# A change to a kernel

A Trainium2 kernel in raw Bass. Each change is traced through the code before it is run; then its result is given, and at the end why.

## The inputs

From the reference program:

~~~python
D_MODEL = 1024
BATCH = 1
SEQ = 512
DEPTH = 2
D_MIX = D_MODEL
D_CONV = D_MIX // 4
D_LRU = D_MIX // 4
D_ATTN = D_MIX // 2
CONV_KERNEL = 31
LRU_HEADS = 4
LRU_HEAD_DIM = D_LRU // LRU_HEADS
LRU_CONV = 4
LRU_C = 8.0
HEAD_DIM = 64
N_Q_HEADS = D_ATTN // HEAD_DIM
N_KV_HEADS = 2
GQA_REP = N_Q_HEADS // N_KV_HEADS
KV_DIM = N_KV_HEADS * HEAD_DIM
WINDOW = 128
BLOCK = 128
REL_BUCKETS = 32
REL_MAX_DIST = 128
D_FF = 2816
ALPHA = (2.0 * DEPTH) ** 0.25
BETA = (8.0 * DEPTH) ** -0.25
LN_EPS = 1e-5
D_IN = 2 * D_CONV + 2 * D_LRU + D_ATTN + 2 * KV_DIM
DEPTH_2 = 1
CTX_LEN = 256
GRID_W = 64
CHUNK = 128
ROWS_PER_CHUNK = CHUNK // GRID_W
EPS = 1e-6
SSD_HEAD_DIM = 64
SSD_HEADS = D_MODEL // SSD_HEAD_DIM
SSD_WIDTH = SSD_HEADS * SSD_HEAD_DIM
SSD_GROUPS = 4
SSD_STATE = 128
SSD_CONV = 3
DT_MIN = 0.001
DT_MAX = 0.1
GN = SSD_GROUPS * SSD_STATE
N_XBC = SSD_WIDTH + 2 * GN
N_SCAN = N_XBC + 2 * SSD_HEADS
MLP_WIDTH = D_MODEL
MLP_GROUP_DIM = 128
N_EXPERTS = 16
def setup_inputs(seed=0):
    out = dict(first_inputs(seed))
    for name, value in second_inputs(seed + 1).items():
        if name != "x":
            out[name + "_2"] = value
    return out
def setup_inputs(seed=0):
    import zlib
    import numpy as np
    out = dict(_drawn_inputs(seed))
    spreads = {}
    factors = {'lru_bx': 8.0, 'attn_sinks': 6.59, 'c_ctx_2': 2.76, 'd_skip_2': 8.0}
    for name, (base, spread) in spreads.items():
        noise = np.random.default_rng([zlib.crc32(name.encode()), seed]).standard_normal(out[name].shape)
        drawn = base * np.exp(spread * noise) if base else spread * noise
        out[name] = __import__('jax').numpy.asarray(drawn.astype(out[name].dtype))
    for name, factor in factors.items():
        out[name] = (out[name] * factor).astype(out[name].dtype)
    return out
~~~

## The kernel

This version passes the check below. Parts that the changes do not touch are left out, as marked.

~~~python
import concourse.bass as bass
from concourse import mybir
from contextlib import ExitStack
import numpy as np
def first_block_program(nc, d, mem):
    f32 = mybir.dt.float32
    ALU, ACT, AX = mybir.AluOpType, mybir.ActivationFunctionType, mybir.AxisListType
    ALPHA = (2.0 * 2) ** 0.25
    L, KT, FT, T = 2, 8, 22, 512
    HEADS, WIN = 8, 128
    SLOTS, HT, HK = 4, T // 2, FT // 2
    ctx = ExitStack()
    with ctx:
        arena, psum, scratch = mem["arena"], mem["psum"], mem["scratch"]
        cursor = [0]
        def place(*shape):
            size = int(np.prod(shape))
# ... lines 18 to 25 left out
        def sem(name):
            return mem["sem"](name)
        xT = place(KT, T)
# ... lines 29 to 47 left out
        band = place(HEADS, 2 * WIN)
        acc = place(T)
# ... lines 50 to 59 left out
        hid_at = cursor[0]
# ... lines 61 to 79 left out
        rows = prob[0].rearrange("p a b -> p (a b)")[:, 0:768].rearrange("p (a b) -> p a b", b=128)
# ... lines 81 to 87 left out
        x_sum = r_flat.rearrange("p (c k h t) -> p c k h t", c=2, k=4, h=2)
# ... lines 89 to 92 left out
        oblocks = [arena[:, hid_at + 5 * HT * i:hid_at + 5 * HT * (i + 1)].rearrange("p (b t) -> p b t", t=HT)
# ... lines 94 to 98 left out
        def bank(b):
            return psum[:, b, :]
# ... lines 101 to 109 left out
        def words(at, *shape):
            size = int(np.prod(shape))
            v = arena[:, at:at + size]
            if len(shape) == 2:
                return v.rearrange("p (a b) -> p a b", b=shape[1])
            if len(shape) == 3:
                return v.rearrange("p (a b c) -> p a b c", b=shape[1], c=shape[2])
            return v
# ... lines 118 to 130 stand in the diff
            return (4, 2) if i % 2 else (0, 2)
        def four_slots(i):
            lo = 2 if i % 2 else 0
            return snaps[:, lo:lo + 4, :].rearrange("p s (i t) -> p s i t", t=128)
        def raw_of(at, i):
            slot = (at + 2 * i) % SLOTS
            base = ring_at + slot * 2048
# ... lines 138 to 145 stand in the diff
            return cur[:, c:c + 1]
        x_in, rows_in, more_rows, oh_in, sink_in, e_out, band_in = map(sem, (
            "x_in", "rows_in", "more_rows", "oh_in", "sink_in", "e_out", "band_in"))
        consts, x_tr, par_tr, par_ok, e_mm, e_ok, y_exp, y_in, lam_ok = map(sem, (
            "consts", "x_tr", "par_tr", "par_ok", "e_mm", "e_ok", "y_exp", "y_in", "lam_ok"))
        ada_in, ada_mm, ada_out, ada_rows_in, ada_tr, silu_ok, par2_ok = map(sem, (
            "ada_in", "ada_mm", "ada_out", "ada_rows_in", "ada_tr", "silu_ok", "par2_ok"))
# ... lines 153 to 158 stand in the diff
        cur_ready = sem("cur_ready")
        finer_ready, prod_done, snap_done, mult_done = map(sem, ("finer_ready", "prod_done", "snap_done", "mult_done"))
        acc_ready, centre_done, diff_ready, sq_ready, delta_done, delta_sq, var_done, small_var, std_ready = map(
            sem, ("acc_ready", "centre_done", "diff_ready", "sq_ready", "delta_done", "delta_sq",
                  "var_done", "small_var", "std_ready"))
        rstd_small, rstd_done, norm_ready = map(sem, ("rstd_small", "rstd_done", "norm_ready"))
        gw_ready, gw_used, xc_ready, gate_mm, gates_ready, decay_ready, m2_ready, mult_ready = map(
            sem, ("gw_ready", "gw_used", "xc_ready", "gate_mm", "gates_ready", "decay_ready",
                  "m2_ready", "mult_ready"))
        lru_ready = sem("lru_ready")
        half_done, acc2_ready, x_lo, tail_done = sem("half_done"), sem("acc2_ready"), sem("x_lo"), sem("tail_done")
        h_diff, h_delta, h_dsq, h_var, h_small, h_std, h_rstd, h_spread, h_norm = map(sem, (
            "h_diff", "h_delta", "h_dsq", "h_var", "h_small", "h_std", "h_rstd", "h_spread", "h_norm"))
        out_sums, y_sums, out_first, out_free, out_res = map(
            sem, ("out_sums", "y_sums", "out_first", "out_free", "out_res"))
        conv_ready, cmean_done, cdiff, csq, cvar_done, cstd, cnorm, y_act, y_dve = map(sem, (
            "conv_ready", "cmean_done", "cdiff", "csq", "cvar_done", "cstd", "cnorm", "y_act",
            "y_dve"))
        s_done, s_used, max_ready, exp_ready, prob_ready, tr_done, pt_ready, o_done, o_used = map(
            sem, ("s_done", "s_used", "max_ready", "exp_ready", "prob_ready", "tr_done",
                  "pt_ready", "o_done", "o_used"))
        UP, OUT, PAIRS, BF = HK, 14, 3, 7
        PARTS = ((0, 3), (3, 3), (6, 3), (9, 2))
        DOWN = 4 * len(PARTS)
        FFN_U, MIX_U = 2 * UP + DOWN, OUT + 1 + PAIRS + 2
        LAYER_U = 2 * FFN_U + MIX_U
        def ffn_at(f):
            return f // 2 * LAYER_U + f % 2 * (FFN_U + MIX_U)
# ... lines 187 to 199 left out
        def landed(g):
            return 16 * sum(loads_of(h) for h in range(g % SLOTS, g + 1, SLOTS))
# ... lines 202 to 211 left out
        def set_at(f, m):
            return 4 * ((m + (f == 2)) % 2)
# ... lines 214 to 224 left out
        def _(sp):
# ... lines 226 to 248 left out
            def ffn_loads(f):
                l, s, at = f // 2, f % 2, ffn_at(f)
# ... lines 251 to 258 left out
                with sp.Fori(1, UP // 2) as i:
                    for p in range(2):
                        pair(i * 2 + p, i * 4 + (at + 2 * p), at + 2 * p, True)
                pair(UP - 1, at + 2 * UP - 2, at + 2 * UP - 2, True)
                for u in range(DOWN):
                    g = at + 2 * UP + u
                    q, (k0, n) = u // 4, PARTS[u % 4]
# ... lines 266 to 272 left out
                    if u == 2:
                        ada_load(6 * f)
                    if u >= 4 and u % 2 == 0:
                        a = 6 * f + (u - 4) // 2
# ... lines 277 to 283 stand in the diff
                      .then_inc(band_in, 16)
            for l in range(L):
                ffn_loads(2 * l)
                if l:
# ... lines 288 to 334 left out
        def _(pool):
# ... lines 336 to 353 left out
            for l in range(1, L):
# ... lines 355 to 359 left out
                for name in ("conv_dw_b", "conv_ln_g", "conv_ln_b", "lru_conv_w", "lru_conv_b",
# ... lines 361 to 364 left out
                    pool.dma_start(rows[at:at + n, 2 * l, :], src).then_inc(more_rows, 16)
# ... lines 366 to 369 left out
            for name, n in (("c_2", 8), ("c_ctx_2", 8), ("ada_b_2", 48), ("norm1_w_2", 8), ("norm2_w_2", 8),
                            ("conv_b_2", 16), ("ssd_norm_w_2", 8), ("final_norm_w_2", 8)):
                v = d[name] if len(d[name].shape) == 1 else d[name][0]
                pool.dma_start(rows[at:at + n, 4, :], v.rearrange("(k p) -> k p", p=128)).then_inc(more_rows, 16)
# ... lines 374 to 376 left out
            def sum_tiles(l, n):
# ... lines 378 to 389 left out
                if n == 1:
# ... lines 391 to 393 left out
                    pool.tensor_tensor(acc, rT[:, 4, :], rT[:, 5, :], ALU.add).then_inc(acc2_ready, 1)
# ... lines 395 to 412 left out
        def _(pe):
            pe.sem_inc(set_free[0], 1)
# ... lines 415 to 443 left out
            def norm_stats(n):
# ... lines 445 to 457 left out
                pe.matmul(bank(at + 1), onesD, rT[:, 7, :], start=False, stop=True).then_inc(delta_done, 1)
# ... lines 459 to 512 left out
            def up_raw(f, m, k0, k1):
# ... lines 514 to 516 left out
                if k0 == 0:
                    pe.wait_ge(w_ready[slot], landed(g))
                    pe.wait_ge(set_free[m], f * 8 + 1)
# ... lines 520 to 526 left out
            def first_halves(l, h, j0, j1):
                for side in range(2):
                    g = mix_at(l) + side
                    if h == 0 and j0 == 0:
                        pe.wait_ge(w_ready[g % SLOTS], landed(g))
# ... lines 532 to 560 left out
            def up_rest(f, m, slot):
                b0 = set_at(f, m)
                wv, sv = w_blocks(slot, 4), w_sums(m, 4)
                pe.wait_ge(sums_ready, f * FFN_U + m + 1)
# ... lines 565 to 576 left out
            def ada_chunk(f, j):
# ... lines 578 to 582 left out
                pe.wait_ge(set_free[(q + 1) % 2], f * 8 + 7 + (q + 1) // 2)
# ... lines 584 to 588 left out
            def ada_columns():
                pe.wait_ge(ada_rows_in, 64 * 24)
                for h in range(2):
                    for g in range(4):
                        mm = pe.matmul(psum[:, set_at(3, 0) + 1, 48 * h:48 * h + 48],
# ... lines 594 to 597 left out
            def products(b0, wv, sv, k, right, first, last, sums_of=None, only=None):
# ... lines 599 to 602 left out
                for i, (b, c, w, x) in enumerate(left):
# ... lines 604 to 607 left out
                    mm = pe.matmul(psum[:, b0 + b, c:c + HT], w, right(x), start=(first and c == 0),
                                   stop=last, skip_group_check=True)
                return mm
            def fine_product(b0, w, extra, x, fine, first):
                w = w.rearrange("p f (d k c) -> p f d k c", d=2, c=128)
                extra = extra.rearrange("p s (k c) -> p s k c", c=128)
                for n in range(7):
                    for k in range(2):
                        left, right = ((w[:, 0, 1, k, :], x(2 + k, 0)), (extra[:, 1, k, :], fine[:, 2, k, :]),
                                       (w[:, 1, 1, k, :], fine[:, 3, k, :]), (extra[:, 0, k, :], fine[:, 0, k, :]),
                                       (w[:, 0, 0, k, :], x(k, 0)), (w[:, 1, 0, k, :], fine[:, 1, k, :]),
                                       (extra[:, 2, k, :], x(2 + k, 1)))[n]
# ... lines 620 to 667 stand in the diff
                for k in range(4):
                    if k_waits:
                        pe.wait_ge(x_ready, (0, 16, 24, 40)[f] + 2 * k + 2)
                    right = {B11: xT[:, k, 0:HT], B21: xT[:, k + 4, 0:HT], B22: xT[:, k + 4, HT:],
                             T1: x_sum[:, 0, k, 0, :], T3: x_sum[:, 0, k, 1, :],
                             T2: x_sum[:, 1, k, 0, :], T4: x_sum[:, 1, k, 1, :]}
# ... lines 674 to 677 left out
            def ffn(f):
                at = ffn_at(f)
                for m in range(2):
                    if f:
                        up_rest(f, m, (at + m) % SLOTS)
                        continue
# ... lines 684 to 690 stand in the diff
                    q, (k0, n) = u // 4, PARTS[u % 4]
                    pe.wait_ge(sums_ready, f * FFN_U + 2 * UP + u + 1)
                    if u % 4 == 0:
                        pe.wait_ge(set_free[q % 2], f * 8 + 7 + q // 2)
# ... lines 695 to 708 left out
                    for only in ((True, False) if q == 0 else (None,)):
                        if only is False:
                            pe.wait_ge(hid_ready, f * 4 + u + 1)
                        for k in range(n):
                            mm = products(set_at(f, q % 2), wv, sv, k, lambda b: hid[:, b, k0 + k, :],
# ... lines 714 to 743 left out
            def scores(l, n):
# ... lines 745 to 750 left out
                first = 0 if n else WIN
# ... lines 752 to 790 left out
            def mixer(l):
                def value_tile(t):
                    g = mix_at(l) + 11
                    if t == 0:
                        pe.wait_ge(w_ready[g % SLOTS], landed(g))
# ... lines 796 to 802 left out
                def unit(n, j0=0, j1=KT):
                    side, g = n % 2, mix_at(l) + n
                    if j0 == 0:
                        pe.wait_ge(w_ready[g % SLOTS], landed(g))
# ... lines 807 to 832 left out
                def out_first_part():
                    g = pair_at(l, 0)
                    pe.wait_ge(w_ready[g % SLOTS], landed(g))
# ... lines 836 to 861 left out
                def out_half(i, h):
                    g = tile_at(l, i)
                    if h == 0:
                        pe.wait_ge(w_ready[g % SLOTS], landed(g))
# ... lines 866 to 938 left out
        def _(act):
# ... lines 940 to 943 left out
            for l in range(1):
# ... lines 945 to 949 left out
                for name in ("conv_dw_b", "conv_ln_g", "conv_ln_b", "lru_conv_w", "lru_conv_b",
# ... lines 951 to 954 left out
                    act.dma_start(rows[at:at + n, 2 * l, :], src).then_inc(rows_in, 16)
# ... lines 956 to 960 left out
            for j, k in enumerate(NORM_ORDER):
                act.wait_ge(x_tr, j + 1)
                act.copy(xT[:, k, :], bank(6 + j % 2)).then_inc(x_ready, 1)
# ... lines 964 to 974 left out
            def norm(n, g):
                act.wait_ge(diff_ready, n * 4 + 4)
                for k in (6, 7):
                    act.activation(xT[:, k, :], rT[:, k, :], ACT.Square).then_inc(sq_ready, 1)
# ... lines 979 to 987 left out
            def half_norm(n, g):
                def squares(h):
# ... lines 990 to 993 left out
                    act.activation(xT[:, 6:8, half(h)], rT[:, 6:8, half(h)], ACT.Square).then_inc(sq_ready, 1)
# ... lines 995 to 1026 left out
            def ffn(f):
                at = ffn_at(f)
                def first_product(to, g, b0):
                    act.wait_ge(unit_done, g + 1)
                    act.copy(to, psum[:, b0, 0:HT]).then_inc(first_ready, 1)
                def snapshot(to, b0):
                    act.copy(snaps[:, to, :], psum[:, b0:b0 + 2, :].rearrange("p b c -> p (b c)")[:, 0:896])\
                       .then_inc(snap_done, 1)
                def silu(i):
                    if i:
                        act.wait_ge(set_free[(i + 1) % 2], f * 8 + 3 + (i - 1) // 2)
                    else:
                        act.wait_ge(set_free[0], f * 8 + 2)
                    gate, _ = gate_up(i)
                    both = snaps[:, gate:gate + 2, 0:T]
                    act.activation(both, both, ACT.Silu).then_inc(silu_done, 1)
# ... lines 1043 to 1067 stand in the diff
                        act.wait_ge(e_ok, 1)
                        act.dma_start(scratch[h:h + 1], erow[h:h + 1, :].unsqueeze(1).to_broadcast([1, 128, 3 * WIN]))\
                           .then_inc(e_out, 16)
                silu(UP - 1)
                n = f // 2 * 3 + f % 2 * 2
                act.activation(junk, eps_ln, ACT.Sqrt)
                for q in range(4):
                    if q == 3:
                        early_squares(n)
                    else:
                        for j in (2 * q, 2 * q + 1):
                            a, b = 6 * f + j, set_at(f, (q + 1) % 2) + j % 2
# ... lines 1080 to 1082 left out
                            act.copy(ada_part, psum[:, b, 0:256]).then_inc(ada_out, 1)
                    first_product(blocks[q % 2][:, 4, :], at + 2 * UP + 4 * q + 3, set_at(f, q % 2))
# ... lines 1085 to 1088 left out
            def exps(l, n):
                act.wait_ge(max_ready, l * 4 + n + 1)
                first = 0 if n else WIN
                for h in range(HEADS):
                    p = prob[n][:, h, first:]
# ... lines 1094 to 1096 left out
            def copies(l, n):
                for r in range(4):
                    act.wait_ge(tr_done, l * 16 + n * 4 + r + 1)
                    first = 0 if n else 1
# ... lines 1101 to 1107 left out
            def mixer(l):
                def put(n):
# ... lines 1110 to 1123 left out
                    act.activation(out, bank(mix_bank(l, n)), func, scale=scale).then_inc(bank_free[n % 2], 1)
# ... lines 1125 to 1146 left out
                act.activation(conv_rstd, bank(3), ACT.Sqrt, bias=eps_conv).then_inc(cstd, 1)
# ... lines 1148 to 1166 left out
                for p in range(PAIRS):
                    act.wait_ge(unit_done, pair_at(l, p) + 1)
                    act.copy(oblocks[p % 2][:, 4, :], psum[:, pair_set(p), 0:HT]).then_inc(out_first, 1)
# ... lines 1170 to 1178 left out
        def _(dve):
# ... lines 1180 to 1188 left out
            def early_diffs(n):
# ... lines 1190 to 1192 left out
                for p in range(2 if n % 3 == 1 else 3):
                    two = rT[:, 2 * p:2 * p + 2, :]
                    dve.tensor_tensor(two, two, centre, ALU.subtract).then_inc(diff_ready, 1)
# ... lines 1196 to 1199 left out
            def norm(n, f):
# ... lines 1201 to 1212 left out
                dve.tensor_tensor(vstd, psum[:, NORM_AT[n] + 2, 0:128], dsq, ALU.subtract).then_inc(small_var, 1)
# ... lines 1214 to 1234 left out
            def half_norm(n):
                f = n // 3 * 2 + n % 3 // 2
                out, b0 = blocks[1], set_at(f, 1)
                def lo_pair():
# ... lines 1239 to 1247 left out
                    dve.scalar_tensor_tensor(out=rT[:, 6:8, 0:HT], in0=out[:, 0:3:2, :], scalar=0.5 / ALPHA,
                                             in1=xT[:, 6:8, 0:HT], op0=ALU.mult, op1=ALU.add).then_inc(h_diff, 1)
# ... lines 1250 to 1253 left out
                def hi_second():
                    dve.wait_ge(tail_done, f * 2 + 2)
                    dve.tensor_tensor(out[:, 1, :], out[:, 1, :], psum[:, b0 + 1, 0:HT], ALU.add)\
                       .then_inc(set_free[1], 1)
                    dve.drain()
                    dve.scalar_tensor_tensor(out=rT[:, 6:8, HT:], in0=out[:, 1:4:2, :], scalar=0.5 / ALPHA,
                                             in1=xT[:, 6:8, HT:], op0=ALU.mult, op1=ALU.add).then_inc(diff_ready, 1)
# ... lines 1261 to 1268 left out
                def minus_delta(h, k):
                    dve.wait_ge(h_delta, n * 4 + 2 * h + 2)
                    both = rT[:, k:k + 5:4, half(h)]
# ... lines 1272 to 1345 left out
            def sums(side, slot, n, loaded, done, wv=None, ready=sums_ready):
                dve.wait_ge(w_ready[slot], loaded)
                if done is not None:
                    dve.wait_ge(unit_done, done)
                wv, sv = w_blocks(slot, n) if wv is None else wv, w_sums(side, n)
                a11, a12, a21, a22 = wv[:, 0, :, 0, :], wv[:, 1, :, 0, :], wv[:, 0, :, 1, :], wv[:, 1, :, 1, :]
                dve.tensor_tensor(sv[:, 0, :, :], a21, a22, ALU.add)
                dve.tensor_tensor(a21, a11, a21, ALU.subtract)
                dve.drain()
                dve.tensor_tensor(sv[:, 1, :, :], sv[:, 0, :, :], a11, ALU.subtract)
                dve.drain()
                dve.tensor_tensor(sv[:, 2, :, :], a12, sv[:, 1, :, :], ALU.subtract).then_inc(ready, 1)
# ... lines 1358 to 1360 left out
            def collect(m, ready, b0):
                dve.wait_ge(first_ready, ready)
                collect_into(blocks[m], b0).then_inc(set_free[m], 1)
# ... lines 1364 to 1374 left out
            def collect_first(f, m):
                b0 = set_at(f, m)
                ps = psum[:, b0:b0 + 4, :].rearrange("p b (h t) -> p (b h) t", h=2)
                base = snaps_at + 2 * m * 896
                def two(at, step):
                    return arena[:, base + at:base + at + 2 * step].rearrange("p (a b) -> p a b", b=step)[:, :, 0:HT]
                def one(at):
                    return words(base + at, HT)
# ... lines 1383 to 1385 left out
                dve.tensor_tensor(two(0, T), twice(T), ps[:, 1:3, :], ALU.add)
                dve.drain()
                dve.tensor_tensor(two(896, HT), twice(T), ps[:, 4:6, :], ALU.add)
                dve.drain()
# ... lines 1390 to 1396 stand in the diff
                    x = x4.rearrange("p (d k) (q c) -> p d k q c", d=2, q=2)
                    low = x4[:, 0:2, :].rearrange("p k (q c) -> p q k c", q=2)
                    dve.tensor_tensor(out[:, 0:2], x[:, :, :, 1, :], low, ALU.subtract)
# ... lines 1400 to 1406 stand in the diff
                    dve.wait_ge(w_ready[(at + 2 * i + m) % SLOTS], landed(at + 2 * i + m))
                dve.tensor_tensor(s1, raw[:, 1, 0], raw[:, 1, 1], ALU.add)
                return dve.tensor_tensor(raw[:, 1, 0], raw[:, 0, 0], raw[:, 1, 0], ALU.subtract)
            def coarse_second(at, i):
                raw, _ = raw_of(at, i)
                dve.tensor_tensor(s2, s1, raw[:, 0, 0], ALU.subtract)
            def coarse_third(at, i):
                raw, _ = raw_of(at, i)
                dve.tensor_tensor(s4_of(i), raw[:, 0, 1], s2, ALU.subtract)
            def fine_sums(at, i, which):
                _, base = raw_of(at, i)
                first, step = (base, ada_slot_at + 512 - base) if which == 0 else (base + 2048, 512)
                def of(f2, d2):
                    at = first + f2 * 1024 + d2 * 256
                    return arena[:, at:at + 2 * step].rearrange("p (m s) -> p m s", s=step)[:, :, 0:256]
                a11, a12, a21, a22 = of(0, 0), of(0, 1), of(1, 0), of(1, 1)
                more = w_extra[:, 2 * which:2 * which + 2, :, :]
                dve.tensor_tensor(more[:, :, 0, :], a21, a22, ALU.add)
                dve.tensor_tensor(a21, a11, a21, ALU.subtract)
                dve.drain()
# ... lines 1427 to 1439 stand in the diff
                dve.drain()
                dve.tensor_tensor(v[:, :, 1, :], v[:, :, 4, :], v[:, :, 6, :], ALU.add)
# ... lines 1442 to 1449 stand in the diff
                dve.drain()
                ins = [snaps[:, s:s + 2, 0:T].rearrange("p h (f t) -> p h f t", f=2) for s in (gate, up)]
                dve.tensor_tensor(hid[:, B11:B11 + 4, i, :].rearrange("p (f h) t -> p h f t", f=2), ins[0], ins[1],
                                  ALU.mult).then_inc(mult_done, 1)
            def ffn(f):
                at = ffn_at(f)
                def hid_sums(part):
                    k0, n = PARTS[part]
                    def of(b, count=1, step=1):
                        return hid[:, b:b + (count - 1) * step + 1:step, k0:k0 + n, :]
                    dve.tensor_tensor(of(T1, 2, 2), of(T3, 2, 2), of(B11, 2), ALU.subtract)
                    dve.drain()
                    dve.tensor_tensor(of(T2), of(B22), of(T1), ALU.subtract)
                    dve.drain()
                    dve.tensor_tensor(of(T4), of(B21), of(T2), ALU.subtract).then_inc(hid_ready, 1)
                finer_x(0)
                coarse_first(at, 1).then_inc(finer_ready, 1)
# ... lines 1467 to 1472 left out
                fine_sums(at, 1, 0)
                finer_x(1)
                finer_x(2)
# ... lines 1476 to 1501 stand in the diff
                hid_sums(0)
                sums(1, n % SLOTS, PARTS[1][1], landed(n), at + 2 * UP)
                hid_sums(1)
                unfold(f, UP - 1)
                n = f // 2 * 3 + f % 2 * 2
                for u in range(DOWN):
                    g, q = at + 2 * UP + u, u // 4
                    if f < 3 and u == 12:
                        dve.drain()
                    if u + 2 < DOWN:
                        sums(side_of(f, u + 2), (g + 2) % SLOTS, PARTS[(u + 2) % 4][1], landed(g + 2), g + 1)
                    elif f == 1 and u + 2 == DOWN:
                        first_sums(f + 1, 0)
                    if u == 0:
                        dve.drain()
                        hid_sums(2)
                        gated(f, UP - 1)
# ... lines 1519 to 1523 left out
                    if u == 14 and f == 3:
                        put_modulation(set_at(f, 0) + 1)
                    if u % 4 == 3 and (f == 3 or q < 3):
                        collect(q % 2, f * 6 + 2 + q + 1, set_at(f, q % 2))
# ... lines 1528 to 1539 left out
            def scores(l, n):
                b, first = n % 2, 0 if n else WIN
# ... lines 1542 to 1544 left out
                dve.tensor_tensor(p, ps[:, :, first:], band[:, :, first:], ALU.add).then_inc(s_used, 1)
# ... lines 1546 to 1550 left out
                dve.tensor_tensor(esink[:, b, :], sink_of[0], mx[:, b, :], ALU.subtract)
                dve.tensor_scalar(nmx[:, b, :], mx[:, b, :], -1.0, None, ALU.mult).then_inc(max_ready, 1)
            def normalise(l, n):
                b, first = n % 2, 0 if n else WIN
                p = prob[n][:, :, first:]
# ... lines 1556 to 1560 left out
                dve.tensor_tensor(p, p, rsum[:, b, :].unsqueeze(2).to_broadcast([128, HEADS, 256 - first]),
                                  ALU.mult).then_inc(prob_ready, 1)
            def taps(out, pad, n, w, bias, first=0, end=None, tiles=(0, 1)):
                for c in range(first, n if end is None else end):
# ... lines 1565 to 1573 left out
                    if c < n - 1:
                        dve.drain()
                return last
            sink_of = [None]
# ... lines 1578 to 1584 stand in the diff
                    if t == 0:
                        dve.memset(cpad[:, :, 0:30], 0.0)
                        dve.memset(lpad[:, :, 0:3], 0.0)
                    dve.tensor_tensor(cpad[:, t, 30:], sg[:, t, :], bank(mix_bank(l, 2 * t)), ALU.mult)\
# ... lines 1589 to 1597 left out
                for t in range(2):
                    dve.tensor_tensor(conv[:, t, :], conv[:, t, :], bank(2), ALU.subtract)\
# ... lines 1600 to 1641 left out
                dve.tensor_tensor(ysum[:, 1], yT[:, 4:8, HT:], ysum[:, 0], ALU.subtract).then_inc(y_sums, 1)
                dve.drain()
                dve.tensor_tensor(ysum[:, 3], yT[:, 4:8, 0:HT], ysum[:, 1], ALU.subtract).then_inc(y_sums, 1)
                dve.tensor_tensor(ysum[:, 2], yT[:, 4:8, HT:], yT[:, 0:4, HT:], ALU.subtract).then_inc(y_sums, 1)
# ... lines 1646 to 1666 left out
            dve.tensor_copy(erow[0:HEADS, WIN:2 * WIN], psum[0:HEADS, 5, 0:WIN]).then_inc(e_ok, 1)
            dve.drain()
            dve.sem_inc(set_free[1], 1)
# ... lines 1670 to 1702 left out
def second_mixer_program(nc, d, mem):
    f32 = mybir.dt.float32
    ALU, ACT, AX = mybir.AluOpType, mybir.ActivationFunctionType, mybir.AxisListType
    KT, T, C = 8, 512, 256
# ... lines 1707 to 1711 left out
    with ctx:
        arena, psum = mem["arena"], mem["psum"]
        cursor = [0]
        def place(*shape):
            size = int(np.prod(shape))
# ... lines 1717 to 1724 left out
        def sem(name):
            return mem["sem"]("m_" + name)
# ... lines 1727 to 1763 left out
        before = arena[:, scan_at:scan_at + 4096]
# ... lines 1765 to 1787 left out
        HT = T // 2
# ... lines 1789 to 1801 left out
        def bank(b):
            return psum[:, b, :]
# ... lines 1804 to 1812 left out
        s = {n: sem(n) for n in names}
        w_ready = [sem("w_ready0"), sem("w_ready1")]
        bank_free = [sem("bank_free0"), sem("bank_free1")]
        unit_done = s["unit_done"]
# ... lines 1817 to 1821 left out
        joint_in = [sem("joint_in0"), sem("joint_in1"), sem("joint_in2")]
# ... lines 1823 to 1826 left out
        mem["expert_in"] = [nc.alloc_semaphore(f"expert_in{i}") for i in range(len(mem["expert_slots"]))]
# ... lines 1828 to 1832 left out
        def _(sp):
# ... lines 1834 to 1899 left out
            for u in range(16, 20):
                joint_load(u, "w_o_2", (u - 16) * 256)
                if u < 19:
                    sp.wait_ge(unit_done, JOINT + u)
                    for n in range(4 * (u - 16), 4 * (u - 16) + 4):
                        name, j, e = ("w_gate_2", "w_up_2")[n // KT], n % KT // 2, n % 2
                        src = d[name][0, e, j * 256:(j + 1) * 256, :]
                        sp.dma_start(early[n], src.rearrange("(p r) c -> p r c", r=2)).then_inc(mem["expert_in"][n], 16)
        @block.gpsimd
        def _(pool):
# ... lines 1910 to 1951 left out
        def _(pe):
# ... lines 1953 to 2211 left out
        def _(act):
# ... lines 2213 to 2217 left out
            def unit_copies(pair, pad, width):
                for side in range(2):
                    act.wait_ge(unit_done, pair * 2 + side + 3)
                    act.copy(pad[:, side, 1:1 + width], psum[:, side, 0:width]).then_inc(bank_free[side], 1)
# ... lines 2222 to 2238 left out
            def token_copies(n, round0):
                for r in range(3 * n):
# ... lines 2241 to 2243 left out
                    act.copy(to, bank(6 + r % 2)).then_inc(s["tr_used"], 1)
# ... lines 2245 to 2277 left out
            def u_out(m, k):
                act.wait_ge(unit_done, m + 3)
                act.activation(uT[:, k, :], bank(m % 2), ACT.Gelu_apprx_tanh).then_inc(bank_free[m % 2], 1)
# ... lines 2281 to 2296 left out
            def silu_z(n):
# ... lines 2298 to 2300 left out
                act.activation(z_at(n), bank(n % 2), ACT.Silu).then_inc(bank_free[n % 2], 1)
# ... lines 2302 to 2352 left out
            for u in range(20):
                act.wait_ge(unit_done, JOINT + u + 3)
                act.copy(blocks[u % 4][:, 4, :], psum[:, 4 * (u % 2), 0:HT]).then_inc(s["first_ok"], 1)
# ... lines 2356 to 2360 left out
        def _(dve):
# ... lines 2362 to 2442 left out
            def weigh(k):
                way, t, _, _ = all_steps[k]
# ... lines 2445 to 2582 left out
            def weight_sums(u):
# ... lines 2584 to 2588 left out
                a11, a12, a21, a22 = wv[:, 0, :, 0, :], wv[:, 1, :, 0, :], wv[:, 0, :, 1, :], wv[:, 1, :, 1, :]
# ... lines 2590 to 2594 left out
                dve.tensor_tensor(sv[:, 2, :, :], a12, sv[:, 1, :, :], ALU.subtract).then_inc(s["sums_ok"], 1)
# ... lines 2596 to 2645 left out
            for u in range(20):
# ... lines 2647 to 2663 left out
                elif u % 4 >= 2:
                    j = u // 4
                    gate = blocks[u % 4 - 2][:, 0:4, :].rearrange("p b t -> p (b t)")
# ... lines 2667 to 2680 left out
def experts_program(nc, d, mem):
    f32 = mybir.dt.float32
    ALU, ACT, AX = mybir.AluOpType, mybir.ActivationFunctionType, mybir.AxisListType
    KT, T, NT, E, CAP, D = 8, 512, 4, 16, 64, 1024
    PAIRS, SLOTS, UNITS = E // 2, 18, 24
    ctx = ExitStack()
    with ctx:
        arena, psum = mem["arena"], mem["psum"]
# ... lines 2689 to 2691 left out
        def place(*shape):
            size = int(np.prod(shape))
# ... lines 2694 to 2748 left out
        s = {n: mem["sem"]("e_" + n) for n in (
# ... lines 2750 to 2754 left out
        w_ready = mem["expert_in"] + [mem["sem"](f"e_w_ready{i}") for i in range(len(mem["expert_in"]), SLOTS)]
        def landed(n):
            return 16 * (n // SLOTS + 1)
# ... lines 2758 to 2761 left out
        def _(sp):
# ... lines 2763 to 2794 left out
        def _(pool):
# ... lines 2796 to 2809 left out
        def _(pe):
# ... lines 2811 to 2887 left out
            def both_experts(bank0, x, n, j):
                for e in range(2):
                    pe.wait_ge(w_ready[(n + e) % SLOTS], landed(n + e))
# ... lines 2891 to 2963 left out
        def _(act):
# ... lines 2965 to 2972 left out
            act.copy(logit_part, psum[:, 2, :]).then_inc(s["part_ok"], 1)
            def rows_out(rounds):
                for r in rounds:
                    act.wait_ge(s["tok_tr"], r + 1)
                    to = res_tok[:, r // 2, :] if r < 2 * NT else gate_row
                    act.copy(to[:, (r % 2) * 512:(r % 2 + 1) * 512], psum[:, 6 + r % 2, :]).then_inc(s["tok_ok"], 1)
# ... lines 2979 to 2989 left out
            act.copy(by_row.rearrange("p w k -> p (w k)"), psum[:, 5, 0:2 * KT]).then_inc(s["perm_ok"], 1)
            act.wait_ge(s["slot_ok"], 1)
            act.copy(aff_rows, psum[0:E, 0, :]).then_inc(s["aff_copied"], 1)
# ... lines 2993 to 3000 left out
            for q in range(PAIRS):
# ... lines 3002 to 3005 left out
                act.copy(hidT[:, 0:4, :].rearrange("p k c -> p (k c)"), psum[:, 0, :]).then_inc(s["hT_act"], 1)
# ... lines 3007 to 3018 left out
        def _(dve):
# ... lines 3020 to 3104 left out
            def add_back(q, m, bank):
                dve.wait_ge(s["sc_done"], q * 8 + (m + 1))
                part = res_tok[:, m // 2, (m % 2) * 512:(m % 2 + 1) * 512]
                dve.tensor_tensor(part, part, psum[:, bank, :], ALU.add).then_inc(s["res_ok"], 1)
# ... lines 3109 to 3158 left out
    nc.clear_and_free_semaphores(mem["expert_in"])
# ... lines 3160 to 3174 left out
def build(nc, d):
    f32 = mybir.dt.float32
    size = 53000
    scratch = nc.dram_tensor("band_scratch", (8, 128, 384), f32, kind="Internal").ap()
    d["res_scratch"] = nc.dram_tensor("residual_scratch", (128, 8, 512), f32, kind="Internal").ap()
    with ExitStack() as ctx:
        mem = {"arena": ctx.enter_context(nc.sbuf_tensor("arena", [128, size], f32)),
               "psum": ctx.enter_context(nc.psum_tensor("psum", [128, 8, 512], f32)),
               "scratch": scratch, "size": size}
        for program in (first_block_program, second_mixer_program, experts_program):
            sems = []
            def sem(name):
                sems.append(nc.alloc_semaphore(name))
                return sems[-1]
            mem["sem"] = sem
# ... lines 3190 to 3206 left out
~~~

## The check

Each version is built for the chip and then run in the instruction-level simulator with its race detector on. The run must end, and the outputs must be finite and agree with the reference within bounds. A version can fail by a data race, a semaphore race, a deadlock, NaN or inf, wrong values, a read of memory that it has not written, or a refusal by the build. The simulator fills memory that was never written with NaN and refuses most reads of bytes that still belong to an earlier tile.

## Change 1, to the kernel above

~~~diff
--- before.py
+++ after.py
@@ -118,13 +118,15 @@
         hid_block = HK * HT
         free_at = hid_at + 5 * hid_block
         finer = [words(at, 4, 2, 128) for at in (hid_at, hid_at + 1024, free_at, free_at + 1024)]
-        p5_even = words(hid_at + 2048, T)
-        p5_odd = acc
+        p5_room = acc
+        fifth_extra = words(hid_at + 2048, 3, 256)
+        finer.append(band.rearrange("p a b -> p (a b)")[:, 3 * WIN:3 * WIN + 1024]
+                     .rearrange("p (a b c) -> p a b c", a=4, b=2))
         x_at = free_at + 2048
         w_extra = words(x_at, 4, 3, 256)
         snaps_at = x_at + 4 * 768
         snaps = words(snaps_at, 6, 7 * 128)
-        assert 2048 + T <= hid_block and snaps_at + 6 * 896 <= mem["size"]
+        assert 2048 + 768 <= hid_block and snaps_at + 6 * 896 <= mem["size"]
         s12 = ada_slot_flat.rearrange("p (f s x) -> p s f x", f=2, s=2)
         s1, s2 = s12[:, 0, :, :], s12[:, 1, :, :]
         def gate_up(i):
@@ -138,8 +140,10 @@
             return arena[:, base:base + 4096].rearrange("p (g f d x) -> p g d f x", g=2, f=2, d=2), base
         def s4_of(i):
             return words(wsum_at + (0 if i % 2 else 1536), 2, 512)
-        def p5_of(i):
-            return p5_odd if i % 2 else p5_even
+        def snaps_ahead(f, i):
+            return f * 41 + (0 if i == 1 else 4 * i - 3)
+        def prods_ahead(f, i):
+            return f * 49 + (0 if i == 1 else 5 * i - 6)
         LNG, LNB, CB, CG, CBB, LW, LB, BA, BX, LAM, CW, C8, NC8 = (
             0, 24, 48, 50, 52, 54, 62, 64, 66, 68, 70, 132, 134)
         def col(c):
@@ -153,6 +157,7 @@
         w_ready = [sem(f"w_ready{i}") for i in range(SLOTS)]
         bank_free = [sem("bank_free0"), sem("bank_free1")]
         set_free = [sem("set_free0"), sem("set_free1")]
+        fifth_x, fifth_ready = sem("fifth_x"), sem("fifth_ready")
         unit_done, x_ready, silu_done = sem("unit_done"), sem("x_ready"), sem("silu_done")
         sums_ready, xs_ready, hid_ready, first_ready, r_ready = map(sem, (
             "sums_ready", "xs_ready", "hid_ready", "first_ready", "r_ready"))
@@ -277,7 +282,7 @@
                         if a % 6 < 5:
                             ada_load(a + 1)
                         ada_send(a)
-                if f == 0:
+                if f % 2 == 0:
                     sp.wait_ge(e_out, 16 * HEADS)
                     sp.dma_start(band, bass.AP(scratch.tensor, scratch.offset + WIN - 1,
                                                [[3 * WIN - 1, 128], [128 * 3 * WIN, HEADS], [1, 2 * WIN]]))\
@@ -620,48 +625,67 @@
                         mm = pe.matmul(psum[:, b0 + n // 4, n % 4 * 128:n % 4 * 128 + 128], left, right,
                                        start=(first and k == 0 and n % 4 == 0), stop=False, skip_group_check=True)
                 return mm
-            def plain_product(b, w, x, first):
+            def plain_product(b, w, x, first, rows=(0, 1)):
                 w = w.rearrange("p f (k c) -> p f k c", c=128)
-                for f2 in range(2):
+                for f2 in rows:
                     for k in range(4):
                         mm = pe.matmul(psum[:, b, f2 * HT:f2 * HT + HT], w[:, f2, k, :], x(k),
                                        start=(first and f2 == 0 and k == 0), stop=False, skip_group_check=True)
                 return mm
+            def of_sum(c, h):
+                return lambda k, q: x_sum[:, c, k, h, q * 128:q * 128 + 128]
+            def low_x(k, q):
+                return xT[:, k, q * 128:q * 128 + 128]
+            def high_x(k, q):
+                return xT[:, k + 4, HT + q * 128:HT + q * 128 + 128]
+            def first_fine_unit(f):
+                at, b0 = ffn_at(f), set_at(f, 0)
+                raw, _ = raw_of(at, 1)
+                n = snaps_ahead(f, 1)
+                pe.wait_ge(finer_ready, f * 5 + 2)
+                pe.wait_ge(set_free[0], f * 8 + 2)
+                plain_product(b0 + 3, s1, lambda k: x_sum[:, 0, k, 0, :], True).then_inc(prod_done, 1)
+                pe.wait_ge(sums_ready, f * FFN_U + 3)
+                fine_product(b0, raw[:, 0, 0], w_extra[:, 0], low_x, finer[0], True).then_inc(prod_done, 1)
+                pe.wait_ge(finer_ready, f * 5 + 3)
+                pe.wait_ge(snap_done, n + 2)
+                fine_product(b0, s2, w_extra[:, 1], of_sum(1, 0), finer[1], False).then_inc(prod_done, 1)
+                plain_product(b0 + 2, raw[:, 0, 1], lambda k: xT[:, k + 4, 0:HT], True).then_inc(unit_done, 1)
+                pe.wait_ge(sums_ready, f * FFN_U + 4)
+                pe.wait_ge(snap_done, n + 3)
+                pe.wait_ge(finer_ready, f * 5 + 4)
+                fine_product(b0, raw[:, 1, 0], w_extra[:, 2], of_sum(0, 1), finer[2], False).then_inc(prod_done, 1)
+                plain_product(b0 + 3, s4_of(1), lambda k: xT[:, k + 4, HT:], False)
+                pe.wait_ge(snap_done, n + 4)
+                pe.wait_ge(finer_ready, f * 5 + 5)
+                fine_product(b0, raw[:, 1, 1], w_extra[:, 3], of_sum(1, 1), finer[3], False).then_inc(unit_done, 1)
             def fine_unit(f, i):
-                at, j, m = ffn_at(f), f * 10 + i - 1, (i + 1) % 2
+                at, m = ffn_at(f), (i + 1) % 2
                 b0 = set_at(f, m)
                 raw, _ = raw_of(at, i)
-                def of_sum(c, h):
-                    return lambda k, q: x_sum[:, c, k, h, q * 128:q * 128 + 128]
-                if i == 1:
-                    pe.wait_ge(finer_ready, f * 5 + 2)
-                else:
-                    pe.wait_ge(sums_ready, f * FFN_U + 2 * i + 1)
+                n = snaps_ahead(f, i)
+                def fifth(rows):
+                    return plain_product(b0 + 3, s1, lambda k: x_sum[:, 0, k, 0, :], True, rows)
+                def second(rows):
+                    return plain_product(b0 + 2, raw[:, 0, 1], lambda k: xT[:, k + 4, 0:HT], True, rows)
+                pe.wait_ge(sums_ready, f * FFN_U + 2 * i + 1)
                 pe.wait_ge(set_free[m], f * 8 + 2 + (i - 1) // 2)
-                if i == 1:
-                    plain_product(b0 + 3, s1, lambda k: x_sum[:, 0, k, 0, :], True).then_inc(prod_done, 1)
-                    pe.wait_ge(sums_ready, f * FFN_U + 2 * i + 1)
-                    fine_product(b0, raw[:, 0, 0], w_extra[:, 0], lambda k, q: xT[:, k, q * 128:q * 128 + 128],
-                                 finer[0], True).then_inc(prod_done, 1)
-                    pe.wait_ge(finer_ready, f * 5 + 3)
-                    pe.wait_ge(snap_done, 5 * j + 2)
-                else:
-                    fine_product(b0, raw[:, 0, 0], w_extra[:, 0], lambda k, q: xT[:, k, q * 128:q * 128 + 128],
-                                 finer[0], True).then_inc(prod_done, 1)
-                    plain_product(b0 + 3, s1, lambda k: x_sum[:, 0, k, 0, :], True).then_inc(prod_done, 1)
-                    pe.wait_ge(snap_done, 5 * j + 1)
+                fine_product(b0, raw[:, 0, 0], w_extra[:, 0], low_x, finer[0], True).then_inc(prod_done, 1)
+                fifth((0,))
+                pe.wait_ge(snap_done, n + 1)
                 fine_product(b0, s2, w_extra[:, 1], of_sum(1, 0), finer[1], False).then_inc(prod_done, 1)
-                plain_product(b0 + 2, raw[:, 0, 1], lambda k: xT[:, k + 4, 0:HT], True).then_inc(unit_done, 1)
+                fifth((1,)).then_inc(prod_done, 1)
                 pe.wait_ge(sums_ready, f * FFN_U + 2 * i + 2)
-                pe.wait_ge(snap_done, 5 * j + 3)
-                if i == 1:
-                    pe.wait_ge(finer_ready, f * 5 + 4)
+                pe.wait_ge(snap_done, n + 2)
                 fine_product(b0, raw[:, 1, 0], w_extra[:, 2], of_sum(0, 1), finer[2], False).then_inc(prod_done, 1)
-                plain_product(b0 + 3, s4_of(i), lambda k: xT[:, k + 4, HT:], False)
-                pe.wait_ge(snap_done, 5 * j + 4)
-                if i == 1:
-                    pe.wait_ge(finer_ready, f * 5 + 5)
-                fine_product(b0, raw[:, 1, 1], w_extra[:, 3], of_sum(1, 1), finer[3], False).then_inc(unit_done, 1)
+                second((0,))
+                pe.wait_ge(snap_done, n + 3)
+                fine_product(b0, raw[:, 1, 1], w_extra[:, 3], of_sum(1, 1), finer[3], False).then_inc(prod_done, 1)
+                second((1,)).then_inc(unit_done, 1)
+                pe.wait_ge(snap_done, n + 4)
+                pe.wait_ge(fifth_x, f + 1)
+                pe.wait_ge(fifth_ready, f * 9 + i - 1)
+                fine_product(b0, s4_of(i), fifth_extra, high_x, finer[4], True).then_inc(unit_done, 1)
             def up_unit(f, m, slot, k_waits):
                 b0 = set_at(f, m)
                 wv, sv = w_blocks(slot, 4), w_sums(m, 4)
@@ -684,7 +708,8 @@
                     pe.wait_ge(sums_ready, f * FFN_U + m + 1)
                     pe.wait_ge(set_free[m], f * 8 + 1)
                     up_unit(f, m, (at + m) % SLOTS, m == 0)
-                for i in range(1, UP):
+                first_fine_unit(f)
+                for i in range(2, UP):
                     fine_unit(f, i)
                 for u in range(DOWN):
                     g = at + 2 * UP + u
@@ -1043,25 +1068,23 @@
                 for m in range(2):
                     first_product(snaps[:, 2 * m, T:T + HT], at + m, set_at(f, m))
                 for i in range(1, UP):
-                    j, b0 = f * 10 + i - 1, set_at(f, (i + 1) % 2)
+                    n, b0 = prods_ahead(f, i), set_at(f, (i + 1) % 2)
                     gate, up = gate_up(i)
+                    act.wait_ge(prod_done, n + 1)
                     if i == 1:
-                        act.wait_ge(prod_done, 4 * j + 1)
-                        act.copy(p5_of(i), bank(b0 + 3)).then_inc(snap_done, 1)
-                        act.wait_ge(prod_done, 4 * j + 2)
-                        snapshot(gate, b0)
-                    else:
-                        act.wait_ge(prod_done, 4 * j + 1)
-                        snapshot(gate, b0)
-                        act.wait_ge(prod_done, 4 * j + 2)
-                        act.copy(p5_of(i), bank(b0 + 3)).then_inc(snap_done, 1)
-                    act.wait_ge(prod_done, 4 * j + 3)
+                        act.copy(p5_room, bank(b0 + 3)).then_inc(snap_done, 1)
+                        act.wait_ge(prod_done, n + 2)
+                    snapshot(gate, b0)
+                    act.wait_ge(prod_done, n + (3 if i == 1 else 2))
                     snapshot(gate + 1, b0)
                     silu(i - 1)
-                    act.wait_ge(prod_done, 4 * j + 4)
+                    act.wait_ge(prod_done, n + 4)
                     act.wait_ge(mult_done, f * UP + i)
                     snapshot(up + 1, b0)
-                    act.wait_ge(unit_done, at + 2 * i + 2)
+                    if i == 1:
+                        act.wait_ge(unit_done, at + 4)
+                    else:
+                        act.wait_ge(prod_done, n + 5)
                     snapshot(up, b0)
                     if f == 0 and 2 <= i < 2 + HEADS:
                         h = i - 2
@@ -1390,7 +1413,8 @@
                 dve.tensor_tensor(one(896), one(896), ps[:, 6, :], ALU.add)
                 dve.tensor_tensor(two(HT, 896), twice(896 + HT), ps[:, 3:5, :], ALU.add).then_inc(set_free[m], 1)
             def finer_x(*which):
-                x4s = xT[:, 0:4, 0:HT], x_sum[:, 1, :, 0, :], x_sum[:, 0, :, 1, :], x_sum[:, 1, :, 1, :]
+                x4s = (xT[:, 0:4, 0:HT], x_sum[:, 1, :, 0, :], x_sum[:, 0, :, 1, :], x_sum[:, 1, :, 1, :],
+                       xT[:, 4:8, HT:])
                 for n in which:
                     x4 = x4s[n]
                     out = finer[n].rearrange("p t (k c) -> p t k c", c=128) if len(finer[n].shape) == 3 else finer[n]
@@ -1400,7 +1424,8 @@
                     dve.drain()
                     dve.tensor_tensor(out[:, 2], x[:, 1, :, 1, :], out[:, 0], ALU.subtract)
                     dve.drain()
-                    dve.tensor_tensor(out[:, 3], x[:, 1, :, 0, :], out[:, 2], ALU.subtract).then_inc(finer_ready, 1)
+                    dve.tensor_tensor(out[:, 3], x[:, 1, :, 0, :], out[:, 2], ALU.subtract)\
+                       .then_inc(fifth_x if n == 4 else finer_ready, 1)
             def coarse_first(at, i):
                 raw, _ = raw_of(at, i)
                 for m in range(2):
@@ -1427,13 +1452,28 @@
                 dve.tensor_tensor(more[:, :, 1, :], more[:, :, 0, :], a11, ALU.subtract)
                 dve.drain()
                 dve.tensor_tensor(more[:, :, 2, :], a12, more[:, :, 1, :], ALU.subtract).then_inc(sums_ready, 1)
+            def fifth_sums(i):
+                w = s4_of(i)
+                a11, a12, a21, a22 = w[:, 0, 0:256], w[:, 0, 256:512], w[:, 1, 0:256], w[:, 1, 256:512]
+                dve.tensor_tensor(fifth_extra[:, 0, :], a21, a22, ALU.add)
+                dve.tensor_tensor(a21, a11, a21, ALU.subtract)
+                dve.drain()
+                dve.tensor_tensor(fifth_extra[:, 1, :], fifth_extra[:, 0, :], a11, ALU.subtract)
+                dve.drain()
+                dve.tensor_tensor(fifth_extra[:, 2, :], a12, fifth_extra[:, 1, :], ALU.subtract)\
+                   .then_inc(fifth_ready, 1)
             def unfold(f, i):
                 b0 = set_at(f, (i + 1) % 2)
                 gate, up = gate_up(i)
                 v = four_slots(i)
                 def wide(n):
                     return v[:, :, n:n + 1, :].to_broadcast([128, 4, 2, 128])
-                dve.wait_ge(snap_done, 5 * (f * 10 + i - 1) + 5)
+                dve.wait_ge(snap_done, snaps_ahead(f, i + 1))
+                if i > 1:
+                    dve.wait_ge(unit_done, ffn_at(f) + 2 * i + 2)
+                    dve.tensor_tensor(snaps[:, gate + 1, :], snaps[:, gate + 1, :],
+                                      psum[:, b0:b0 + 2, :].rearrange("p b c -> p (b c)")[:, 0:896], ALU.add)
+                    dve.drain()
                 dve.tensor_tensor(v[:, :, 0:2, :], wide(4), v[:, :, 0:2, :], ALU.add)
                 dve.drain()
                 dve.tensor_tensor(v[:, :, 4:6, :], wide(1), v[:, :, 3:6:2, :], ALU.add)
@@ -1442,8 +1482,9 @@
                 dve.tensor_tensor(v[:, :, 2:4, :], wide(5), v[:, :, 2:4, :], ALU.add)
                 dve.drain()
                 both = snaps[:, gate:gate + 2, 0:T]
-                dve.tensor_tensor(both, both, psum[:, b0 + 2:b0 + 4, :], ALU.add).then_inc(set_free[(i + 1) % 2], 1)
-                dve.tensor_tensor(snaps[:, up + 1, 0:T], snaps[:, up + 1, 0:T], p5_of(i), ALU.add)
+                dve.tensor_tensor(both, both, psum[:, b0 + 2:b0 + 4, :], ALU.add)
+                dve.tensor_tensor(snaps[:, up + 1, 0:T], snaps[:, up + 1, 0:T], p5_room if i == 1 else bank(b0 + 3),
+                                  ALU.add).then_inc(set_free[(i + 1) % 2], 1)
             def gated(f, i):
                 gate, up = gate_up(i)
                 dve.wait_ge(silu_done, f * UP + i + 1)
@@ -1476,26 +1517,36 @@
                 fine_sums(at, 1, 1)
                 finer_x(3)
                 for i in range(1, UP):
-                    j = f * 10 + i - 1
+                    n = prods_ahead(f, i)
                     if i == 1:
                         collect_first(f, 1)
                     else:
                         unfold(f, i - 1)
-                        fine_sums(at, i, 1)
+                        if i == 2:
+                            fine_sums(at, i, 1)
+                        fifth_sums(i)
+                        gated(f, i - 1)
                     if i + 1 < UP:
-                        dve.wait_ge(prod_done, 4 * j + 2)
+                        dve.wait_ge(prod_done, n + (1 if i == 1 else 3))
                         coarse_first(at, i + 1)
                     else:
-                        n = at + 2 * UP
-                        sums(0, n % SLOTS, PARTS[0][1], landed(n), at + 2 * i)
-                    gated(f, i - 1)
+                        g = at + 2 * UP
+                        sums(0, g % SLOTS, PARTS[0][1], landed(g), at + 2 * i)
+                    if i == 1:
+                        gated(f, 0)
                     if i + 1 < UP:
-                        dve.wait_ge(prod_done, 4 * j + 3)
+                        dve.wait_ge(prod_done, n + 3)
+                        dve.drain()
                         coarse_second(at, i + 1)
                         dve.drain()
                         coarse_third(at, i + 1)
                         dve.drain()
                         fine_sums(at, i + 1, 0)
+                        if i == 1:
+                            finer_x(4)
+                        else:
+                            dve.wait_ge(prod_done, n + 5)
+                            fine_sums(at, i + 1, 1)
                 n = at + 2 * UP + 1
                 dve.wait_ge(unit_done, at + 2 * UP)
                 dve.drain()
@@ -1578,7 +1629,7 @@
             def mixer(l):
                 if l == 0:
                     dve.wait_ge(sink_in, 16)
-                    dve.wait_ge(band_in, 16)
+                dve.wait_ge(band_in, 16 * l + 16)
                 sink_of[0] = sinks[:, l * HEADS:(l + 1) * HEADS]
                 for t in range(2):
                     dve.wait_ge(bank_free[1], l * BF + t + 1)
~~~

### Trace

1. The diff, in order:
 - Addresses: `p5_room = acc`; `fifth_extra` is 768 words at `hid_at + 2048`; `finer[4]` is words 384..1408 of `band`.
 - Helpers `snaps_ahead` and `prods_ahead`; new semaphores `fifth_x`, `fifth_ready`.
 - SP: `band` is loaded for f = 0 and f = 2.
 - PE: `first_fine_unit` for i = 1. `fine_unit` for i = 2..10 splits two plain products by rows and makes the `s4` product fine, in b0 and b0+1.
 - ACT: `prod_done` thresholds; the p5 copy stays only for i = 1.
 - DVE: `finer_x(4)`, `fifth_sums`, a longer `unfold`, a reordered loop.
 - `mixer(l)` waits for `band_in` at 16*l+16.

2. Space and shapes. `hid_block` = 11*256 = 2816 and 2048+768 = 2816, so the assert holds exactly. `finer[0:2]` end at `hid_at + 2048`, where `fifth_extra` begins. The band slice is 1024 = 4*2*128 words, inside 2048. `fine_product` splits `s4_of(i)` as f=2, d=2, k=2, c=128 (1024 words) and `fifth_extra` as 3, 2, 128. `high_x` is called with k up to 3, reaching `xT[:, 7, 384:512]`. All legal.

3. `prod_done` counts. `first_fine_unit` increments four times (s1, fine 1, fine 2, fine 3); fine 4 goes to `unit_done`. `fine_unit` increments five times: fine 1, fine 2, `fifth((1,))`, fine 3, fine 4. Per f that is 4+45 = 49. `prods_ahead` gives 0, 4, 9, ..., 44 for i = 1, 2, 3, ..., 10. These match.

4. `snap_done` counts. Unit 1 has p5, gate, gate+1, up+1, up: five. The others have four, so 5+36 = 41. `snaps_ahead(f, 2)` = 5 and `snaps_ahead(f, 11)` = 41, so `unfold(f, i)` waits for exactly its own last snapshot. In unit i, PE waits n+1 before fine 2, n+2 before fine 3, n+3 before fine 4 and n+4 before the restarted fifth product. Each is the snapshot of the preceding sum in b0, b0+1.

5. `sums_ready` counts: (1,0)=3, (1,1)=4, (2,0)=5 in trip 1, (2,1)=6 early in trip 2, then (3,0)=7 and (3,1)=8 in trip 2, up to (10,0)=21, (10,1)=22 in trip 9. `sums(0, ...)` gives 23 in trip 10, the value down unit u = 0 waits for. `fifth_ready` gains nine per f, and PE waits f*9+i-1: 1 at i = 2, 9 at i = 10. `finer_ready` remains five per f, since `n == 4` increments `fifth_x`, awaited at f+1.

6. Does splitting the plain product break accumulation? `fifth((0,))` has start at f2 == 0, k == 0. `fifth((1,))` never has start, and writes columns 256..511 of b0+3. The Trainium skill's PSUM page says the first start clears the whole bank's bits over the written quadrants, and a later matmul overwrites where the bit is clear. The fine products between go to b0 and b0+1 and, with `first` False, have no start, so they clear nothing. `second` in b0+2 is alike. The restarted product has start at n = 0 and n = 4, once in each of its banks. Closed.

7. Arithmetic. Formerly b0+3 held s1·T1 + s4·B22, added to gate+1, while p5 (s1·T1 alone) was added to up+1. Now for i > 1 b0+3 holds s1·T1 only, added to both; the seven s4 pieces join `snaps[:, gate + 1, :]` before unfolding, which is linear. For i = 1 the old form remains with `p5_room`. `fifth_sums` forms a21+a22, a11-a21, minus a11, and a12 minus that, the pattern of `fine_sums`. The values agree.

8. Bank conflicts. ACT snapshots b0, b0+1 while PE writes b0+3 (`fifth`) or b0+2 (`second`). DVE in `unfold` reads b0..b0+3 after `unit_done >= at + 2i + 2`, the last product, and after ACT's `snap_done`. PE returns to the set only after `set_free`, now on the final `up + 1` operation, which for i > 1 is the last PSUM read. Does that one increment also cover the earlier `both` operation? The Trainium skill describes the VectorE queue as strict FIFO, with the next operation held until the pipe empties; the final `up + 1` operation follows it. Closed.

9. Reuse of weights.
 - `s1`: last read by `fifth((1,))`, prod n+3; `coarse_first` waits for n+3, or n+1 at i = 1, where s1 comes first.
 - `s2` and `w_extra[0:2]`: last read by fine 2, within n+3 in both forms.
 - `w_extra[2:4]`: `prod_done` n+5 before `fine_sums(at, i+1, 1)`; for unit 2 it is written after `unfold(f, 1)`, whose five snapshots imply unit 1 finished.
 - `s4_of(i+1)` overwrites `s4_of(i-1)`, released by the new `unit_done` wait in `unfold(f, i-1)`.
 - `fifth_extra`: the same wait precedes `fifth_sums(i)`.
 - `sums(0, ...)` in trip 10 waits for at+20, the end of unit 9, before replacing its s4 at `wsum_at`.

10. The first `unit_done` of a unit now comes after fine 4 and `second((1,))`, so every raw slot and s1, s2 have been read by then. A weight load or an ada load released by either increment is safe. The bodies of `pair` and `ada_load` are left out, but both increments are later than the final raw read.

11. VectorE read-after-write. A drain follows the gate+1 addition. `coarse_first` to `coarse_second` has the added `dve.drain()`, and `coarse_third` to `fine_sums` keeps one. `fifth_sums(i)` reads s4 from the previous trip, drained there. `gated` drains after its silu wait, covering `unfold`'s last writes. `finer_x(4)` drains between dependent steps. Closed.

12. Deadlock, trip i = 2. DVE needs unit 1 done, then posts (2,1), `fifth_ready` 1, and waits silu 1. ACT gives silu 1 after gate+1 of unit 2, which needs only fine 1 and fine 2 of unit 2, hence `sums_ready` 5 from trip 1. `gated(f, 1)` then allows `snapshot(up + 1)`, fine 4, prod n+5, and DVE moves on. Trip 6 is the same: silu 5 needs fine 2 of unit 6, whose sums were made in trip 5. Trip 10 has no further coarse work; after the loop `unit_done` at+22 needs `fifth_ready` 9, already posted. No cycle.

13. Snapshot slots. Unit i+1's gate slots equal unit i-1's. ACT had waited `mult_done` f*UP+i, that is `gated(f, i-1)`, inside unit i. Up slots wait for the same gating. Closed.

14. `band`. The riskiest question: can the f = 0 load meet PE still reading `finer[4]` in unit 10? `e_out` reaches 128 after ACT's trip 9, which alone would not protect. The load, however, stands after the u loop on SP. The u = 15 load reuses the slot of down unit 11 of the four-slot ring, past unit 10. The slot wait's own line is left out, but the ring forces that release. Before f = 1, `scores` of mixer 0 reads band on DVE, the engine that then writes `finer[4]`. For f = 2 it is rewritten, then reloaded from `scratch` into all 2048 words. `band_in` reaches 32 only then, so mixer 1 cannot read stale fine values. After f = 3 no printed line reads it.

15. `finer_x(4)` reads `xT[:, 4:8, HT:]`, already an operand of the coarse x sums. After trip 10, `hid_sums(0)` overwrites `finer[0]` words after `unit_done` at+22; `fifth_extra` covers k = 8..10 of that block, written by later parts only.

16. Weighing. No fault was found. The riskiest new access is `finer[4]` inside `band`; the post-loop position of the load and `dve.wait_ge(band_in, 16 * l + 16)` close it. Left over are unseen SP waits and any unseen user of `band`. The forecast is a pass.

Verdict before the run: it passes the check (chance of passing: 88 in 100).

### Result

The version passed the check. It also gave the right result on a Trainium2 chip.

## Why change 1 passed

A near version failed with a data race:

~~~text
RaceCondition: Single-core race (core 0)
READ(arena) without proper synchronization with prior op WRITE(arena) which is DVE instruction #113, but this READ is only synchronized with DVE instructions through #111.
Prior Instruction I-9459 : DVE TensorTensor wait:S[w_ready3]>=64 out=[dt.float32@arena_set+25021:[[53000, 128], [1024, 2], [1, 512]]] in=[dt.float32@arena_set+14722:[[53000, 128], [1024, 2], [1, 512]], dt.float32@arena_set+15234:[[53000, 128], [1024, 2], [1, 512]]] op=AluOpType.add 
[cut]
~~~

From that version to this one:

~~~diff
--- before.py
+++ after.py
@@ -1537,4 +1537,5 @@
                     if i + 1 < UP:
                         dve.wait_ge(prod_done, n + 3)
+                        dve.drain()
                         coarse_second(at, i + 1)
                         dve.drain()
~~~

The weak place is the pair `coarse_first`, then `coarse_second`. `coarse_first` writes `s1` from `raw[:, 1, 0]` and `raw[:, 1, 1]`, and `coarse_second` reads it in `dve.tensor_tensor(s2, s1, raw[:, 0, 0], ALU.subtract)`. Before change 1, `gated(f, i - 1)` stood between them, and its `dve.drain()` ordered the two. Change 1 moves `gated` ahead of `coarse_first` for i > 1 and keeps it between them only at i = 1. The added `dve.drain()` replaces the lost ordering; `wait_ge(prod_done, n + 3)` waits for PE, not for DVE's own write.

The near version lacks only that drain. Its message names an add whose inputs lie 512 words apart and whose output is `[1024, 2], [1, 512]`: the `s1` add. The wait `S[w_ready3]>=64` fits unit 3, in trip i = 2, if `loads_of` (left out) gives two loads for each ring unit. The reader is cut off, but the only DVE read of `s1` in the printed lines is in `coarse_second`, and the version that passed differs only by the drain in front of it.

The deciding rule is in the message: a read needs synchronization with the earlier DVE write. The Trainium skill agrees that the automatic pipeline flush does not make same-engine read-after-write safe. It also measured that one intervening DVE operation removed the stale read, and the write to `raw[:, 1, 0]` intervenes here. Harm to a chip from the near version is therefore open, not run.

The trace in hindsight. Step 11 decided it: "`coarse_first` to `coarse_second` has the added `dve.drain()`".

Step 4 is false for unit 1 in "PE waits n+1 before fine 2": `first_fine_unit` waits n+2, n+3 and n+4 before fine 2, 3 and 4, because the p5 copy is its first `snap_done`, and it has no restarted fifth product.

Step 8 is false in "the next operation held until the pipe empties": the skill says an operation that is not held starts earlier, and the flush is no visibility fence. It is also false for unit 1 in "after `unit_done >= at + 2i + 2`": `unfold(f, 1)` has no such wait, and its `snap_done` wait covers those reads.

Step 9 is false for i = 2 in "released by the new `unit_done` wait in `unfold(f, i-1)`": `unfold(f, 1)` skips that wait, and its five `snap_done` counts protect `s4_of(1)`. For the same reason "the same wait precedes `fifth_sums(i)`" is false at i = 2, where no earlier unit of that f has read `fifth_extra`.

Step 10 is false for unit 1 in "now comes after fine 4": its first `unit_done` follows fine 2 and the plain product.

Steps 10, 14 and 15 leaned on left-out load, slot-wait or layout lines; the pass settles these doubts for the simulator.

To carry over. When a change moves a DVE helper out from between a write and a dependent DVE read, check whether that helper held the only explicit drain between them, trip by trip; a wait on another engine's semaphore does not order DVE's own write for this checker when that engine has not itself been ordered behind the write.
